# A change to a kernel

A Trainium2 kernel in raw Bass. Each change is traced through the code before it is run; then its result is given, and at the end why.

## The inputs

From the reference program:

~~~python
D_MODEL = 1024
BATCH = 1
SEQ = 256
DEPTH = 1
HEAD_DIM = 64
SWA_Q_HEADS = 8
SWA_KV_HEADS = 2
SWA_GROUP = SWA_Q_HEADS // SWA_KV_HEADS
WINDOW = 128
FOX_HEADS = 4
MLA_HEADS = 4
MLA_Q_RANK = 256
MLA_KV_RANK = 128
MLA_NOPE_DIM = 64
MLA_ROPE_DIM = 32
MLA_V_DIM = 64
ROPE_THETA = 10000.0
REL_BUCKETS = 32
REL_MAX_DIST = 128
D_FF = 2816
CONV_WIDTH = 3
Q_BLOCK = 128
EPS = 1e-6
NEG_INF = -1e30
SWA_WIDTH = SWA_Q_HEADS * HEAD_DIM
FOX_WIDTH = FOX_HEADS * HEAD_DIM
MLA_WIDTH = MLA_HEADS * MLA_V_DIM
MIX_WIDTH = SWA_WIDTH + FOX_WIDTH + MLA_WIDTH
SWA_COLS = (SWA_Q_HEADS + 2 * SWA_KV_HEADS) * HEAD_DIM
FOX_COLS = 3 * FOX_HEADS * HEAD_DIM + FOX_HEADS
MLA_COLS = MLA_Q_RANK + MLA_KV_RANK + MLA_ROPE_DIM
IN_COLS = SWA_COLS + FOX_COLS + MLA_COLS
MLA_QK_DIM = MLA_NOPE_DIM + MLA_ROPE_DIM
DEPTH_2 = 2
N_SB_HEADS = 8
N_MOBA_HEADS = 8
N_ATT_HEADS = N_SB_HEADS + N_MOBA_HEADS
ATT_W = N_ATT_HEADS * HEAD_DIM
SB_QBLOCK = 128
MOBA_BLOCK = 256
MOBA_TOPK = 3
NEG = -1e30
def setup_inputs(seed=0):
    out = dict(first_inputs(seed))
    for name, value in second_inputs(seed + 1).items():
        if name != "x":
            out[name + "_2"] = value
    return out
def setup_inputs(seed=0):
    import zlib
    import numpy as np
    out = dict(_drawn_inputs(seed))
    spreads = {}
    factors = {'swa_sinks': 3.27, 'conv_b': 2.961, 'ret_gn_2': 4.108}
    for name, (base, spread) in spreads.items():
        noise = np.random.default_rng([zlib.crc32(name.encode()), seed]).standard_normal(out[name].shape)
        drawn = base * np.exp(spread * noise) if base else spread * noise
        out[name] = __import__('jax').numpy.asarray(drawn.astype(out[name].dtype))
    for name, factor in factors.items():
        out[name] = (out[name] * factor).astype(out[name].dtype)
    return out
~~~

## The kernel

This version passes the check below. Parts that the changes do not touch are left out, as marked.

~~~python
import math
from contextlib import ExitStack
import concourse.bass as bass
import numpy as np
from concourse import mybir
F32 = mybir.dt.float32
F32R = mybir.dt.float32r
ACT = mybir.ActivationFunctionType
ALU = mybir.AluOpType
P = 128
S = 256
D = 1024
DT = D // P
# ... lines 14 to 16 left out
EPS = 1e-6
# ... lines 18 to 22 left out
BAND = 384
# ... lines 24 to 86 left out
    for at, steps_, f in ADA_STEPS:
# ... lines 88 to 101 left out
ARENA = 17152
ADA0 = ARENA - 2 * CHUNK
EARLY = [("y", 2048), ("sq", 2048)]
# ... lines 105 to 107 left out
FFN = EARLY + [("u", 1024), ("g", 512), ("hid", 512)]
ATT2 = [("q", 2048), ("k", 2048), ("v", 2048)] + TAB2 + [("z", 384 * 8), ("s", 1152)]
RET = [("q", 2048), ("k", 2048), ("v", 4096)] + TAB3 + [("inner", 1536), ("t", 2048), ("sq", 1024), ("g", 2048), ("rb", S)]
# ... lines 111 to 143 left out
ROW_STAGE = {FFNPRE: 0, L0: 1}
# ... lines 145 to 154 left out
    at = 0
# ... lines 156 to 164 left out
MLA_OUT, SWA_OUT, FOX_OUT = range(3)
# ... lines 166 to 169 left out
def build(nc, dram):
    ctx = ExitStack()
    with ctx:
        def sb(name, n, dt=F32, parts=P):
            return ctx.enter_context(nc.sbuf_tensor(name, [parts, n], dt))
        def sem(name):
            return ctx.enter_context(nc.semaphore(name))
# ... lines 177 to 184 left out
        ident, ones = sb("ident", P), sb("ones", S)
# ... lines 186 to 189 left out
        stat, warm, row_stat = sb("stat", 32), sb("warm", 16), sb("row_stat", 32)
# ... lines 191 to 195 left out
        cond_silu = arena[:, ADA0 - D:ADA0]
        ada_raw = [arena[:, ADA0 + i * CHUNK:ADA0 + (i + 1) * CHUNK] for i in range(2)]
        def parts(table, end=ADA0 - D):
# ... lines 199 to 204 left out
        e0, a1, ff, a2, rt = parts(EARLY), parts(ATT1), parts(FFN), parts(ATT2), parts(RET, ARENA)
# ... lines 206 to 211 left out
        mix_rows = arena[:, ADA0:ADA0 + 2 * D]
        kn_at = sum(n for _, n in ATT1[:[name for name, _ in ATT1].index("kn")])
        kn_and_v = arena[:, kn_at + S:kn_at + 3 * S]
        a1["mixed"], a1["sq"] = (arena[:, ADA0 + 2 * D + i * RING * S:ADA0 + 2 * D + (i + 1) * RING * S] for i in range(2))
        def col(name, j, n=1, rows=P):
            o = COLS[name][0]
            return cols[0:rows, o + j:o + j + n]
        psum = [ctx.enter_context(nc.psum_tensor(f"psum{i}", [P, 512], F32)) for i in range(8)]
        lin, sco, tra, att = psum[0:2], psum[2:4], psum[4:6], psum[6:8]
        ssum = sco[0][:, 0:6]
        turned, side = tra, att[1]
        def sums_bank(i):
            return {LATENT: side, FFNPRE: att[0], L0: att[0]}.get(i, sco[0])[:, 0:6]
        def spread_bank(i, g):
            return {LATENT: side, FFNPRE: att[1], L0: att[1]}.get(i, sco[1])[:, g * S:(g + 1) * S]
        x_in = [sem(f"x_in{i}") for i in range(2)]
        cols_in, tab1_in, tab2_in, tab3_in = (sem(n) for n in ("cols_in", "tab1_in", "tab2_in", "tab3_in"))
        onehot_in, ident_in, band_out, bias_in, y_out = sem("onehot_in"), sem("ident_in"), sem("band_out"), sem("bias_in"), sem("y_out")
        raw_in = [sem(f"raw_in{i}") for i in range(RAW_SLOTS)]
        hi_ready, split_ready, half_done = sem("hi_ready"), sem("split_ready"), sem("half_done")
        row_done = sem("row_done")
        lin_free = [sem(f"lin_free{i}") for i in range(2)]
# ... lines 234 to 239 stand in the diff
        mix_part, mla_scaled, swa_left, row_y = (sem(n) for n in ("mix_part", "mla_scaled", "swa_left", "row_y"))
        ada_in = [sem(f"ada_in{i}") for i in range(2)]
        ada_sum, ada_out, cond_in, cond_ready = (sem(n) for n in ("ada_sum", "ada_out", "cond_in", "cond_ready"))
        ones_filled, band_ps, band_ready = sem("ones_filled"), sem("band_ps"), sem("band_ready")
        sq_ready, ssum_ready, pre_added = sem("sq_ready"), sem("ssum_ready"), sem("pre_added")
        ms_ready, root_ready = sem("ms_ready"), sem("root_ready")
        diag_ready, rbc_ready, t_ready = sem("diag_ready"), sem("rbc_ready"), sem("t_ready")
        hh_ready, h_tiles, x_tiles = sem("hh_ready"), sem("h_tiles"), sem("x_tiles")
        odd_tiles = sem("odd_tiles")
        first_in, first_hi, first_lo = sem("first_in"), sem("first_hi"), sem("first_lo")
        gain_ready, z_shift_hi, z_shift_lo, z_hh, z_tiles = (sem(n) for n in ("gain_ready", "z_shift_hi", "z_shift_lo", "z_hh", "z_tiles"))
        rbc_copied, first_left, settled, first_products = (sem(n) for n in ("rbc_copied", "first_left", "settled", "first_products"))
        sq_added, busy_ready = sem("sq_added"), sem("busy_ready")
        x_gains, pool_tiles, rbc_twin = sem("x_gains"), sem("pool_tiles"), sem("rbc_twin")
        dve_chain, act_chain = sem("dve_chain"), sem("act_chain")
        rot_ready, rot_done, f_in, f_ln, f_ready = (sem(n) for n in (
            "rot_ready", "rot_done", "f_in", "f_ln", "f_ready"))
        scores, scores_read, exps, probs, trans, trans_out, pv, att_out, o_hi, o_tiles = (sem(n) for n in (
            "scores", "scores_read", "exps", "probs", "trans", "trans_out", "pv", "att_out", "o_hi", "o_tiles"))
        z_ready, z_masked, z_neg, z_exp, z_ln, lm_ready, z_sum, z_sticks, stick = (sem(n) for n in (
            "z_ready", "z_masked", "z_neg", "z_exp", "z_ln", "lm_ready", "z_sum", "z_sticks", "stick"))
        conv_in, conv_tap, gelu_ready, hid_ready, hid_hh, hid_tiles = (sem(n) for n in (
            "conv_in", "conv_tap", "gelu_ready", "hid_ready", "hid_hh", "hid_tiles"))
        ret_rot, ret_s, ret_inner, v_centred, ret_o, ret_sq, ret_added, ret_ssum, ret_ms, ret_root, ret_diag, ret_rbc = (
            sem(n) for n in ("ret_rot", "ret_s", "ret_inner", "v_centred", "ret_o", "ret_sq", "ret_added", "ret_ssum", "ret_ms",
                             "ret_root", "ret_diag", "ret_rbc"))
        ret_t, ret_y, ret_hh, ret_tiles, ret_first = (sem(n) for n in ("ret_t", "ret_y", "ret_hh", "ret_tiles", "ret_first"))
# ... lines 267 to 287 left out
        NORM = {
            PRE: (x[:, :], e0["sq"], e0["y"], lambda k: col("pre", k), no_shift, hh, hl),
            LATENT: (a1["lat"], a1["s"], a1["lat"], lambda k: col("qlat", k) if k < 2 else col("kvlat", 0), no_shift, hid_hi, hid_lo),
            FFNPRE: (x[:, :], e0["sq"], e0["y"], lambda k: col("ffnpre", k), no_shift, hh, hl),
            FINAL: (x[:, :], e0["sq"], e0["y"], lambda k: col("final", k), None, None, None),
        }
        for i, layer, which in ((L0, 0, 0), (L0F, 0, 3), (L1, 1, 0), (L1F, 1, 3)):
            NORM[i] = (x[:, :], e0["sq"], e0["y"],
# ... lines 296 to 377 left out
        def ret_bank(h):
            return (tra, att)[h % 2]
        ret_rbc_of = lambda h: sco[1][:, h % 2 * S:h % 2 * S + S]
        def of_head(ap, n):
            return ap[:, n * 384:(n + 1) * 384]
        stick_bank = lambda n: (sco + tra)[n % 4][:, 0:384]
        def start_bank(ph, c, b):
            first = (sco, tra) if ph.name in ("up", "qkv") else (tra, att)
            return first[c][b] if c < 2 else lin[(ph.unit0 + 3 + b) % 2]
        SPARE = {"up": {5: att[0], 6: att[1]}, "gu0": {5: sco[0], 6: sco[1]}, "gu1": {5: sco[0], 6: sco[1]}}
        def spare(ph, c):
            return c in SPARE.get(ph.name, {})
        def bank_of(ph, c):
            return SPARE[ph.name][c] if spare(ph, c) else lin[(ph.unit0 + c) % 2]
        def row_bank(ph, r, n):
            return lin[(ph.unit0 + n) % 2] if r else sco[n]
        def row_of(r, n):
            return e0["y"][:, r * D + n * 512:r * D + (n + 1) * 512]
        def mix_row(r, n):
            return mix_rows[:, r * D + n * 512:r * D + (n + 1) * 512]
# ... lines 398 to 400 left out
        def out_bank(first, r, n):
            return lin[out_unit(first, r, n) % 2] if r == 0 or first == OUT_MLA else sco[n]
# ... lines 403 to 405 left out
        def ring(p):
            return slice(p % RING * S, (p % RING + 1) * S)
        def out_ready(eng, c, first, r, n):
            if (r, n) == (1, 1):
                eng.wait_ge(half_done, 2 * (PH["w_out"].chunk0 + c + 1))
            else:
# ... lines 412 to 418 stand in the diff
        block = ctx.enter_context(nc.Block())
        @block.sync
        def _(sp):
            for k in (0, DT // 2):
                cut = slice(k * S, (k + DT // 2) * S)
                sp.dma_start(x[:, cut], dram["x"][:, cut]).then_inc(x_in[2 * k // DT], 16)
            sp.dma_start(ident[:, :], dram["ident"]).then_inc(ident_in, 16)
# ... lines 426 to 443 left out
            def phase(ph):
# ... lines 445 to 462 left out
                steps(sp, ph.n, *{"up": (10, 0), "gu0": (12, 1), "dn0": (6, 0), "gu1": (18, 0)}.get(ph.name, (4, 0)), one)
# ... lines 464 to 471 left out
            for k in range(0, DT, 2):
# ... lines 473 to 477 left out
                sp.dma_start(dram["out"][:, cut], e0["y"][:, cut]).then_inc(y_out, 16)
            sp.wait_ge(y_out, 16 * DT // 2)
        @block.gpsimd
        def _(pool):
            added = [0]
            def add_squares(i):
                sq, k0 = NORM[i][1], 0
                for n in NORM_GROUPS[i]:
                    acc = sq[:, k0 * S:(k0 + 1) * S]
                    for k in range(k0 + 1, k0 + 1 + additions(i, n)):
# ... lines 488 to 490 left out
                        nc.gpsimd.tensor_tensor(acc, acc, sq[:, k * S:(k + 1) * S], ALU.add).then_inc(sq_added, 1)
# ... lines 492 to 512 left out
            def odd_rest(k):
                cut = slice(k * S, (k + 1) * S)
                pool.wait_ge(hh_ready, k + 1)
                nc.gpsimd.tensor_tensor(h_lo[:, cut], e0["y"][:, cut], h_hi[:, cut].bitcast(F32), ALU.subtract).then_inc(odd_tiles, 1)
# ... lines 517 to 535 left out
            for i in range(len(NORM_GROUPS)):
# ... lines 537 to 542 left out
                if i == L1:
                    for h in range(RET_H):
# ... lines 545 to 548 left out
                        nc.gpsimd.tensor_tensor(rt["sq"][:, 0:S], rt["sq"][:, 0:S], rt["sq"][:, S:2 * S], ALU.add).then_inc(ret_added, 1)
                if i == FFNPRE:
                    steps(pool, PH["up"].n, 2, 1, hidden)
                if i == FINAL:
                    pool.wait_ge(x_gains, DT)
                    pool.wait_ge(rbc_copied, len(DEFERRED) + 1)
                    for k in range(FINAL_SPLIT, DT):
                        cut = slice(k * S, (k + 1) * S)
                        nc.gpsimd.tensor_tensor(e0["y"][:, cut], e0["y"][:, cut], e0["sq"][:, 0:S], ALU.mult).then_inc(pool_tiles, 1)
        @block.scalar
        def _(act):
            chain = [0]
            def link(ins):
                chain[0] += 1
                ins.then_inc(act_chain, 1)
                act.wait_ge(act_chain, chain[0])
# ... lines 565 to 579 left out
            def square(i, k=0, n=1, src=None):
                to, at = NORM[i][1], slice(k * S, (k + n) * S)
                nc.scalar.activation(to[:, at], NORM[i][0][:, at] if src is None else src, ACT.Square).then_inc(sq_ready, n)
            def warm_root(i):
                nc.scalar.activation(warm[:, i:i + 1], ones[:, 0:1], ACT.Sqrt)
            def root(i):
                n = 2 * len(NORM_GROUPS[i])
                act.wait_ge(ms_ready, nth(i))
                nc.scalar.activation(stat[:, 6:6 + n], stat[:, 0:n], ACT.Sqrt).then_inc(root_ready, 1)
# ... lines 589 to 607 left out
            nc.scalar.activation(e0["sq"][:, 4 * S:6 * S], x[:, 4 * S:6 * S], ACT.Square).then_inc(sq_ready, 4)
# ... lines 609 to 615 left out
            nc.scalar.activation(band, tra[0][0:8, 0:BAND], ACT.Copy).then_inc(band_ready, 1)
# ... lines 617 to 644 left out
            def square_pair(p):
                act.wait_ge(att_out, p + 1)
                nc.scalar.activation(hid_hi[:, mix_cut(p)], a1["mixed"][:, ring(p)], ACT.Identity, scale=col("group", PAIR_TILE[p]))\
# ... lines 648 to 655 left out
            def scale_mla():
                act.wait_ge(mix_fac, 1)
                units_done(act, out_unit(OUT_SWA, 0, 0))
                for r in range(2):
                    nc.scalar.activation(mix_rows[:, r * D:(r + 1) * D], mix_rows[:, r * D:(r + 1) * D], ACT.Identity,
                                         scale=mix_factor(MLA_OUT, r)).then_inc(mla_scaled, 1)
            def mix_roots(first):
                at, n = 32 * first, 2 if first else 4
                act.wait_ge(mix_ms, first + 1)
                nc.scalar.activation(mix_stat[:, at + 6:at + 6 + n], mix_stat[:, at:at + n], ACT.Sqrt).then_inc(mix_root, 1)
            def leave_features(c, to, scale=1.0):
                act.wait_ge(half_done, 2 * (c + 1))
                bank = lin[UNIT_OF[c] % 2]
                leave(nc.scalar.activation(to, bank[:, 0:to.shape[1]], ACT.Copy, scale=scale), UNIT_OF[c])
# ... lines 670 to 677 left out
            square(LATENT, 0, 3)
# ... lines 679 to 697 left out
            def leave_latent(u, *todo):
# ... lines 699 to 702 left out
                for to, a, b, scale in todo:
                    ins = nc.scalar.activation(to, lin[u % 2][:, a:b], ACT.Copy, scale=scale)
# ... lines 705 to 719 left out
            link(nc.scalar.activation(g, side[:, 0:S], ACT.Identity, bias=col("fbias", 0)))
            link(nc.scalar.activation(a, g, ACT.Abs))
            nc.scalar.activation(a, a, ACT.Exp, scale=-1.0).then_inc(f_in, 1)
# ... lines 723 to 751 left out
            warm_root(GROUP)
            mix_roots(0)
            square_pair(7)
            scale_mla()
            mix_roots(1)
            hi(out0 + 3)
# ... lines 758 to 765 stand in the diff
                        else:
                            unit = out_unit(OUT_FOX, r, n)
                            act.wait_ge(lin_free[unit % 2], unit // 2 + 1)
# ... lines 769 to 796 stand in the diff
                    act.wait_ge(half_done, 2 * (ph.chunk0 + c + 1) - int(c == 2 and b == 0))
                    ins = nc.scalar.activation(settled_chunk(i, c)[:, b * ZW:b * ZW + n], start_bank(ph, c, b)[:, 0:n], ACT.Copy)
                    if b == 0:
                        ins.then_inc(first_left, 1)
                    else:
                        leave(ins, ph.unit0 + c)
            def start_deferred(i):
                ph = PH[AHEAD[i]]
                if i in ROW_STAGE:
                    hi(ph.chunk0 + 2, ahead=0)
                root(i)
                if i in ROW_STAGE:
# ... lines 809 to 812 left out
                if i in ROW_STAGE:
# ... lines 814 to 852 left out
            def conv_start(step):
# ... lines 854 to 857 left out
                for s in range(2):
                    ins = nc.scalar.activation(
                        ff["u"][:, 512 * (j % 2) + S * s:512 * (j % 2) + S * s + S],
                        bank_of(ph, j)[:, S * s:S * s + S], ACT.Identity,
                        scale=at_col(step.n(lambda c: cw + 88 + 2 * (c - 1) + s)),
                        bias=at_col(step.n(lambda c: cb + 2 * (c - 1) + s)))
                ins.then_inc(conv_in, 1)
            def conv_settled(c):
# ... lines 866 to 868 left out
                for b in range(2):
                    ins = nc.scalar.activation(ff["u"][:, 512 * (c % 2) + S * b:512 * (c % 2) + S * b + S], settled_tile(FFNPRE, c, b),
                                               ACT.Identity, scale=at_col(cw + 88 + 2 * c + b), bias=at_col(cb + 2 * c + b))
# ... lines 872 to 950 left out
            def round_pair(j):
                act.wait_ge(pv, HEADS1 + 2 * j + 2)
                nc.scalar.activation(hid_hi[:, j * S:(j + 1) * S], att[(PAIRS1 + j) % 2][:, 0:S], ACT.Copy).then_inc(o_hi, 1)
# ... lines 954 to 961 left out
            def copy_moba(p):
                for h in range(2):
                    act.wait_ge(trans, HEADS1 + 2 * p + h + 1)
                    nc.scalar.activation(turned2(p, h), tra[h][:, 0:384], ACT.Copy).then_inc(trans_out, 1)
# ... lines 966 to 1069 left out
            def by_final_gain(k):
                cut = slice(k * S, (k + 1) * S)
                nc.scalar.activation(e0["y"][:, cut], x[:, cut], ACT.Identity, scale=col("final", k)).then_inc(x_gains, 1)
# ... lines 1073 to 1122 left out
            for c in range(4, ph.n + 1):
# ... lines 1124 to 1129 left out
                if at_rstd(c) is not None:
# ... lines 1131 to 1133 left out
                    nc.scalar.activation(st[:, 6:8], st[:, 0:2], ACT.Sqrt).then_inc(ret_root, 1)
# ... lines 1135 to 1157 left out
            nc.scalar.activation(e0["sq"][:, 0:S], tra[0][:, 0:S], ACT.Copy).then_inc(rbc_copied, 1)
        @block.tensor
        def _(pe):
# ... lines 1161 to 1230 left out
            def keep_busy(n, bank=tra[1]):
                for _ in range(n):
                    nc.tensor.matmul(bank[:, 0:S], busy[:, 0:P], busy[:, :], start=True, stop=True)
            def sums(i, wait=0, bank=tra[1], first=True, last=True):
                sq, k0, added = NORM[i][1], 0, gathered_before(i)
                keep_busy(wait, bank)
# ... lines 1237 to 1263 left out
            def norm(i, wait=8, chain=14, bank=tra[1]):
# ... lines 1265 to 1278 left out
            nc.tensor.matmul(tra[0][0:8, 0:BAND], col("rel", 0, 8, BUCKETS + 1), onehot, start=True, stop=True).then_inc(band_ps, 1)
# ... lines 1280 to 1380 left out
            def rotate_keys():
# ... lines 1382 to 1384 left out
                rotate(tra[0], a1["perm"], a1["kr"]).then_inc(rot_ready, 1)
# ... lines 1386 to 1434 left out
            def turn_gates():
                for r in range(2):
                    ins = nc.tensor.matmul(side[:, r * P:(r + 1) * P], a1["gate"][:, S + r * P:S + r * P + P], ident[:, :],
# ... lines 1438 to 1456 left out
            def out_piece(c, first, r, n, ks=(0, 1)):
# ... lines 1458 to 1466 left out
                for k in ks:
# ... lines 1468 to 1470 left out
                    w = slice(k * D + n * 512, k * D + (n + 1) * 512)
# ... lines 1472 to 1506 left out
            def by_rows(ph, c):
# ... lines 1508 to 1514 left out
                for k, r, n in order:
                    if k not in seen:
                        seen.add(k)
# ... lines 1518 to 1521 left out
                    bank, w = row_bank(ph, r, n), slice(k * D + n * 512, k * D + (n + 1) * 512)
                    t = (2 * c + k) * S + r * P
                    nc.tensor.matmul(bank[:, :], hid_hi[:, t:t + P], whi[:, w], start=c == 0 and k == 0, stop=False, skip_group_check=True)
                    nc.tensor.matmul(bank[:, :], hid_lo[:, t:t + P], whi[:, w], start=False, stop=False, skip_group_check=True)
                    ins = nc.tensor.matmul(bank[:, :], hid_hi[:, t:t + P], wlo[:, w], start=False, stop=last and k == 1, skip_group_check=True)
                    if r == 1 and n == 1:
                        ins.then_inc(half_done, 1)
                    elif last and k == 1:
# ... lines 1530 to 1549 stand in the diff
                whi, wlo = weights(ph.chunk0 + c, Step(c), ph)
                cut2, blocks, half_at = ph.halves(c)[1][0] // P, 2 * DT, 0
                order = [(b, k) for b in range(2) for k in range(DT)]
                if c == 0:
                    order.sort(key=lambda o: o[1])
                for n, (b, k) in enumerate(order):
# ... lines 1556 to 1569 left out
            def deferred_phase(name, i, sums_at, rhs=None, k0=lambda c: 0, spread_at=0):
# ... lines 1571 to 1574 left out
                start_chunk(ph, 0, i, {} if i in ROW_STAGE else hooks)
                start_chunk(ph, 1, i, {spread_at: lambda: spread(i), **(hooks if i in ROW_STAGE else {})})
# ... lines 1577 to 1625 left out
            def rotate_heads(r):
# ... lines 1627 to 1629 left out
                nc.tensor.matmul(att[r % 2][:, :], a2["perm"], rotated(r), start=True, stop=True).then_inc(rot_ready, 1)
            def pair_values(j, weights_of):
# ... lines 1632 to 1635 left out
                for kt in range(2):
                    for h in range(2):
                        v, pT, o = v2[:, kt, HD * (2 * j + h):HD * (2 * j + h) + HD], weights_of(h), att[(PAIRS1 + j) % 2][HD * h:HD * h + HD, 0:S]
# ... lines 1639 to 1651 left out
            def moba_scores(p):
# ... lines 1653 to 1657 left out
                for m in range(2):
                    for h in range(2):
                        q, k = half(a2["q"], PAIRS_SB + p, h), half(a2["k"], PAIRS_SB + p, h)
                        if m == 0:
                            nc.tensor.matmul(sco[h][:, P:384], q[:, P:S], k, start=True, stop=False, skip_group_check=True)
                        else:
                            nc.tensor.matmul(sco[h][:, 0:P], q[:, 0:P], k[:, 0:P], start=False, stop=True, skip_group_check=True)\
                                .then_inc(scores, 1)
            def moba_turn(p):
# ... lines 1667 to 1669 left out
                for h in range(2):
                    for m in range(3):
                        ins = nc.tensor.transpose(tra[h][:, m * P:(m + 1) * P], pair_of2(p, h)[:, m * P:(m + 1) * P], ident[:, :])
                    ins.then_inc(trans, 1)
            def run(*todo):
                def now():
                    for stage, n in todo:
# ... lines 1677 to 1729 left out
            def ret_scores(h):
                out = sco[h % 2]
# ... lines 1732 to 1787 left out
        def _(dve):
            chain = [0]
            def link(ins):
                chain[0] += 1
                ins.then_inc(dve_chain, 1)
                dve.wait_ge(dve_chain, chain[0])
            tt, stt, ts = nc.vector.tensor_tensor, nc.vector.scalar_tensor_tensor, nc.vector.tensor_scalar
            def lo(chunk, step=None, ph=None, ahead=None):
# ... lines 1796 to 1800 left out
                for half, (a, b) in enumerate(of.halves(c)):
# ... lines 1802 to 1804 left out
                    tt(w_lo[s][:, a:b], raw[chunk % RAW_SLOTS][:, a:b], w_hi[s][:, a:b].bitcast(F32), ALU.subtract)\
                        .then_inc(split_ready, 1)
            def rstd(i):
# ... lines 1808 to 1810 left out
                for g, nt in enumerate(sizes):
                    ins = ts(stat[:, 2 * g:2 * g + 2], sums_bank(i)[:, 2 * g:2 * g + 2], 1.0 / (nt * P), EPS, ALU.mult, ALU.add)
                ins.then_inc(ms_ready, 1)
                refine(root_ready, nth(i), stat, n)
# ... lines 1815 to 1818 left out
                for c in range(n):
                    ts(diag[:, c * P:(c + 1) * P], ident[:, :], stat[:, 24 + c:25 + c], -0.5, ALU.mult, ALU.mult).then_inc(diag_ready, 1)
            def refine(ready, count, st, n):
                m, r, a = st[:, 0:n], st[:, 12:12 + n], st[:, 18:18 + n]
                dve.wait_ge(ready, count)
                link(nc.vector.reciprocal(r, st[:, 6:6 + n]))
                link(tt(a, r, m, ALU.mult))
                link(tt(a, a, r, ALU.mult))
                link(stt(st[:, 24:24 + n], a, -3.0, r, ALU.add, ALU.mult))
            def scale_tile(i, k):
                src, _, tmp, gain_ = NORM[i][:4]
                cut = slice(k * S, (k + 1) * S)
                return stt(tmp[:, cut], src[:, cut], gain_(k), spread_bank(i, group_of(i, k)), ALU.mult, ALU.mult)
# ... lines 1832 to 1839 left out
            def tiles_of(i):
                _, _, tmp, _, shift, hi_, lo_ = NORM[i]
                def rest_of(k):
                    cut = slice(k * S, (k + 1) * S)
                    dve.wait_ge(hh_ready, tiles_before(i) + k + 1)
                    if shift(k) is None:
                        ins = tt(lo_[:, cut], tmp[:, cut], hi_[:, cut].bitcast(F32), ALU.subtract)
                    else:
                        ins = stt(lo_[:, cut], tmp[:, cut], shift(k), hi_[:, cut].bitcast(F32), ALU.add, ALU.subtract)
# ... lines 1849 to 1851 left out
                        rest_of(k)
                    if i == PRE and k in (1, 3):
                        first_quarter(2 + k // 2)
                scale_tiles(i, then)
            def norm_h(i, meanwhile=None):
                rstd(i)
# ... lines 1858 to 1865 stand in the diff
                        ins.then_inc(row_copied, 1)
                    else:
# ... lines 1868 to 1885 stand in the diff
                        rest_of(k - 1)
                rest_of(DT - 1)
            def piece(step, f):
                slot = f(step.j) % 2
                sums, o = ada_sums[:, 2 * slot:2 * slot + 2], COLS["ada_b"][0]
                dve.wait_ge(ada_in[slot], step.n(lambda c: 16 * (f(c) // 2 + 1)))
                for b in range(2):
                    w = ada_raw[slot][:, b * D:(b + 1) * D]
                    ins = nc.vector.tensor_tensor_reduce(w, w, cond_silu, 1.0, 0.0, ALU.mult, ALU.add, sums[:, b:b + 1])
                ins.then_inc(ada_sum, 1)
                dve.wait_ge(ada_sum, step.n(lambda c: f(c) + 1))
                tt(mod[:, bass.ds(step.n(lambda c: 2 * f(c)), 2)], sums, cols[:, bass.ds(step.n(lambda c: o + 2 * f(c)), 2)],
                   ALU.add).then_inc(ada_out, 1)
# ... lines 1899 to 1902 left out
            sq = e0["sq"]
            dve.wait_ge(x_in[1], 16)
            link(tt(sq[:, 1536:2048], x[:, 1536:2048], x[:, 1536:2048], ALU.mult))
            dve.wait_ge(sq_ready, 2)
            link(tt(sq[:, 0:512], sq[:, 0:512], sq[:, 1536:2048], ALU.add))
            dve.wait_ge(sq_ready, 4)
            tt(sq[:, 0:512], sq[:, 0:512], sq[:, 512:1024], ALU.add).then_inc(pre_added, 1)
            dve.wait_ge(x_in[0], 16)
            def first_quarter(q):
                dve.wait_ge(hi_ready if q % 2 else first_hi, q // 2 + 1)
                tt(w_lo[0][:, q * 512:(q + 1) * 512], raw[0][:, q * 512:(q + 1) * 512], w_hi[0][:, q * 512:(q + 1) * 512].bitcast(F32),
# ... lines 1914 to 1919 left out
            def rotary(n, tile, cos, sin, nt):
                dve.wait_ge(rot_ready, n + 1)
                rot = ROT_BANK[n][:, 0:nt * S]
                link(tt(v3(tile, nt), v3(tile, nt), over(cos, nt), ALU.mult))
                tmp = ROT_TMP[n]
                link(tt(v3(tmp, nt), v3(rot, nt), over(sin, nt), ALU.mult))
                tt(tile, tile, tmp, ALU.add).then_inc(rot_done, 1)
            ROT_BANK = [tra[0], side] + att + att
            ROT_TMP = [a1["f_q"], a1["f_k"]] + [a2["rot"]] * 4
            def score_pair(p):
                for h in range(2):
# ... lines 1931 to 1937 left out
                    nc.vector.tensor_tensor_reduce(s[:, 0:P], sco[h][:, 0:P], head["bias"][0], 1.0, first, ALU.add, ALU.max, top[:, 0:1])
                    link(nc.vector.tensor_tensor_reduce(s[:, P:384], sco[h][:, P:384], head["bias"][1], 1.0, first, ALU.add, ALU.max,
                                                        top[:, 1:2]))
                    ts(pair_stats(p, "neg")[:, 2 * h:2 * h + 2], top, -1.0, None, ALU.mult).then_inc(scores_read, 1)
            def weigh_pair(p):
                dve.wait_ge(exps, 2 * p + 2)
                total, part = pair_stats(p, "sum"), pair_stats(p, "part")
                if heads1[2 * p]["sink"] is not None:
                    total = pair_stats(p, "total")
                    link(tt(total, pair_stats(p, "sum"), pair_stats(p, "sink"), ALU.add))
                link(nc.vector.reciprocal(part, total))
                s = v3(pair_of(a1["s"], p), 2)
                for at, block in ((slice(0, P), 0), (slice(P, 384), 1)):
                    parts_ = part[:, block:4:2].unsqueeze(2).to_broadcast([P, 2, at.stop - at.start])
                    ins = tt(s[:, :, at], s[:, :, at], parts_, ALU.mult)
                ins.then_inc(probs, 2)
            def pair_to_mixed(p):
# ... lines 1955 to 1957 left out
                nc.vector.tensor_copy(a1["mixed"][:, ring(p)], att[0][:, 0:S]).then_inc(att_out, 1)
            def mixed_rest(p):
                dve.wait_ge(mix_hh, p + 1)
                stt(hid_lo[:, mix_cut(p)], a1["mixed"][:, ring(p)], col("group", PAIR_TILE[p]), hid_hi[:, mix_cut(p)].bitcast(F32),
                    ALU.mult, ALU.subtract).then_inc(mix_tiles, 1)
            def mix_means(groups):
                dve.wait_ge(mix_sum, 8 if FOX_OUT in groups else 6)
                for j, g in enumerate(groups):
                    at = 32 * (g == FOX_OUT) + 2 * j
                    ins = ts(mix_stat[:, at:at + 2], side[:, 2 * g:2 * g + 2], 1.0 / (len(MIX_GROUPS[g]) * P), EPS, ALU.mult, ALU.add)
                ins.then_inc(mix_ms, 1)
            def mix_factors(first):
                at, n = 32 * first, 2 if first else 4
                refine(mix_root, first + 1, mix_stat[:, at:at + 32], n)
                ts(mix_stat[:, at + 28:at + 28 + n], mix_stat[:, at + 24:at + 24 + n], -0.5, None, ALU.mult).then_inc(mix_fac, 1)
# ... lines 1973 to 1978 stand in the diff
                        leave(ins, out_unit(first, r, n))
                    else:
                        ins.then_inc(swa_left if g == SWA_OUT else row_y, 1)
            lo(LAT1)
            lo(KA)
            dve.wait_ge(cond_ready, 1)
# ... lines 1985 to 2020 left out
            link(stt(a, g, 0.0, a, ALU.min, ALU.subtract))
            link(nc.vector.tensor_tensor_scan(g, ones[:, :], a, 0.0, ALU.mult, ALU.add))
# ... lines 2023 to 2029 left out
            ts(a1["f_q"], g, col("fsel", 0), col("fsel", 1), ALU.mult, ALU.add)
            ts(a1["f_k"], g, col("fsel", 2), col("fsel", 3), ALU.mult, ALU.add).then_inc(f_ready, 1)
# ... lines 2032 to 2058 left out
            def gain(i):
# ... lines 2060 to 2063 left out
                stt(gscale[:, 8 * n:8 * n + 8], mod[:, at:at + 8], 1.0, col("norms2", 8 * n, 8), ALU.add, ALU.mult).then_inc(gain_ready, 1)
                dve.wait_ge(gain_ready, n + 1)
            def shift_rest(i, part=0):
                dve.wait_ge(z_shift_hi, z_parts_before(i) + part + 1)
                tt(z_shift(i, 1, part), shifts(i, part), z_shift(i, 0, part).bitcast(F32), ALU.subtract).then_inc(z_shift_lo, 1)
            def norm_deferred(i):
# ... lines 2070 to 2073 left out
                if i in ROW_STAGE:
# ... lines 2075 to 2077 left out
                def scale(k):
                    cut = slice(k * S, (k + 1) * S)
                    stt(tmp[:, cut], x[:, cut], gain_(k), rbc_copy(i), ALU.mult, ALU.mult).then_inc(t_ready, 1)
                def rest_of(k):
                    cut = slice(k * S, (k + 1) * S)
                    dve.wait_ge(hh_ready, tiles_before(i) + k + 1)
                    if shift(k) is None:
                        ins = tt(lo_[:, cut], tmp[:, cut], hi_[:, cut].bitcast(F32), ALU.subtract)
                    else:
                        ins = stt(lo_[:, cut], tmp[:, cut], shift(k), hi_[:, cut].bitcast(F32), ALU.add, ALU.subtract)
                    ins.then_inc(h_tiles, 1)
                at = {1: [(3, 0)], 3: [(3, 1)], 6: [(4, 0)]} if i in ROW_STAGE else {1: [(2, 0)], 3: [(2, 1)], 4: [(3, 0), (3, 1)], 6: [(4, 0)]}
                scale(0)
                for k in range(DT):
                    if k + 1 < DT:
                        scale(k + 1)
                    rest_of(k)
                    for c, part in at.get(k, ()):
# ... lines 2096 to 2190 left out
            def stick_mask(n):
                dve.wait_ge(z_ready, n + 1)
                tt(of_head(a2["z"], n), stick_bank(n), a2["strict"], ALU.add).then_inc(z_masked, 1)
            def stick_negative(n):
                dve.wait_ge(z_masked, n + 1)
                z = of_head(a2["z"], n)
                stt(of_head(a2["e"], n), z, -1.0, z, ALU.mult, ALU.min).then_inc(z_neg, 1)
            def stick_softplus(n):
                dve.wait_ge(z_ln, n + 1)
                e = of_head(a2["e"], n)
                stt(e, of_head(a2["z"], n), 0.0, e, ALU.max, ALU.add).then_inc(lm_ready, 1)
            def stick_rest(n):
                dve.wait_ge(z_sum, n + 1)
                tt(of_head(a2["z"], n), stick_bank(n), of_head(a2["z"], n), ALU.add).then_inc(z_sticks, 1)
            def rotate_heads(r):
                rotary(2 + r, rotated(r), a2["cos"], a2["sin"], 2)
            def pair_to_split(j):
                dve.wait_ge(o_hi, j + 1)
                cut = slice(j * S, (j + 1) * S)
                tt(hid_lo[:, cut], att[(PAIRS1 + j) % 2][:, 0:S], hid_hi[:, cut].bitcast(F32), ALU.subtract).then_inc(o_tiles, 1)
            def score_moba(p):
                for h in range(2):
# ... lines 2213 to 2219 left out
                    ts(pair_stats(p, "neg")[:, 2 * h:2 * h + 2], top, -1.0, None, ALU.mult).then_inc(scores_read, 1)
# ... lines 2221 to 2293 left out
            def swiglu(ph, base, i):
# ... lines 2295 to 2305 left out
                for c in range(DEFERRED_CHUNKS):
# ... lines 2307 to 2312 left out
                    stt(ff["hid"][:, cut], settled_tile(i, c, 1), shift_sum(i, c, 1), ff["g"][:, cut], ALU.add, ALU.mult).then_inc(first_products, 1)
# ... lines 2314 to 2344 left out
            def ret_rotary(c):
# ... lines 2346 to 2362 left out
                tt(to[:, 1, :], to[:, 1, :], rot[:, 0, :], ALU.add).then_inc(ret_rot, 1)
# ... lines 2364 to 2375 left out
            def ret_rstd(h):
                st = ret_stat[:, 32 * (h % 2):32 * (h % 2) + 32]
                dve.wait_ge(ret_ssum, h + 1)
                ts(st[:, 0:2], ssum[:, 0:2], 1.0 / RET_DV, GN_EPS, ALU.mult, ALU.add).then_inc(ret_ms, 1)
# ... lines 2380 to 2384 left out
                for r in range(2):
                    ts(diag[:, r * P:(r + 1) * P], ident[:, :], st[:, 24 + r:25 + r], -0.5, ALU.mult, ALU.mult).then_inc(ret_diag, 1)
# ... lines 2387 to 2396 left out
            def ret_gate(h):
# ... lines 2398 to 2406 left out
                for m in range(2):
                    to = slice((4 * h + 2 * m) * S, (4 * h + 2 * m) * S + 512)
                    dve.wait_ge(ret_hh, 2 * h + m + 1)
                    tt(hid_lo[:, to], t[:, 512 * m:512 * m + 512], hid_hi[:, to].bitcast(F32), ALU.subtract).then_inc(ret_tiles, 2)
# ... lines 2411 to 2450 left out
            for k in range(0, FINAL_SPLIT, 2):
                dve.wait_ge(x_gains, k + 2)
                y = v3(e0["y"][:, k * S:(k + 2) * S], 2)
                tt(y, y, over(spread_bank(FINAL, 0), 2), ALU.mult).then_inc(x_tiles, 2)
# ... lines 2455 to 2460 left out
    earlier = (key < query).astype(f32)
# ... lines 2462 to 2504 left out
def lay_out(i):
# ... lines 2506 to 2556 left out
    at = [D * part + D // 2 * kind for kind in range(2) for part in range(2)]
# ... lines 2558 to 2569 left out
    def rows(v):
        return np.concatenate([v, np.zeros((P - v.shape[0], v.shape[1]), f32)], 0)
    turn = np.arange(P)[:, None] % 32
# ... lines 2573 to 2586 left out
def program(nc, arrays):
# ... lines 2588 to 2590 left out
    rows = nc.dram_tensor("band_rows", (P, 8 * BAND), F32, kind="Internal")
# ... lines 2592 to 2603 left out
~~~

## The check

Each version is built for the chip and then run in the instruction-level simulator with its race detector on. The run must end, and the outputs must be finite and agree with the reference within bounds. A version can fail by a data race, a semaphore race, a deadlock, NaN or inf, wrong values, a read of memory that it has not written, or a refusal by the build. The simulator fills memory that was never written with NaN and refuses most reads of bytes that still belong to an earlier tile.

## Change 1, to the kernel above

~~~diff
--- before.py
+++ after.py
@@ -234,6 +234,7 @@
         mla_units, v_rows, gate_turned = sem("mla_units"), sem("v_rows"), sem("gate_turned")
         rows_done, row_sq, row_copied, row_ms, row_root, row_diag, row_turned, row_x = (sem(n) for n in (
             "rows_done", "row_sq", "row_copied", "row_ms", "row_root", "row_diag", "row_turned", "row_x"))
+        row_factor = sem("row_factor")
         settled_conv, settled_qk = sem("settled_conv"), sem("settled_qk")
         mix_sq, mix_sum, mix_ms, mix_root, mix_fac, mix_hh, mix_tiles = (sem(n) for n in (
             "mix_sq", "mix_sum", "mix_ms", "mix_root", "mix_fac", "mix_hh", "mix_tiles"))
@@ -412,7 +413,9 @@
                 eng.wait_ge(mix_part, (1 if first == OUT_MLA else 4 if first == OUT_SWA else 7) + 2 * r + n)
         mix_factor = lambda g, r: mix_stat[:, 32 * (g == FOX_OUT) + 28 + 2 * (g == SWA_OUT) + r:32 * (g == FOX_OUT) + 29 + 2 * (g == SWA_OUT) + r]
         def turned_rows(k):
-            return (tra + att)[k // 2][:, k % 2 * S:k % 2 * S + S]
+            bank, at = ((tra[0], 0), (tra[1], 0), (tra[1], S), (att[0], 0), (att[0], S), (att[1], 0), (att[1], S), (tra[0], S))[k]
+            return bank[:, at:at + S]
+        TURN_ENDS = (0, 2, 4, 6, 7)
         row_diag_of = lambda r: diag[:, (4 + r) * P:(5 + r) * P]
         def rotated(r):
             return a2["q" if r < 2 else "k"][:, (4 + r % 2 * 2) * S:(6 + r % 2 * 2) * S]
@@ -758,8 +761,16 @@
             def round_shift(i, part=0):
                 act.wait_ge(gain_ready, (L0, L0F, L1, L1F).index(i) + 1)
                 nc.scalar.activation(z_shift(i, 0, part), shifts(i, part), ACT.Copy).then_inc(z_shift_hi, 1)
+            def row_roots(stage, r):
+                act.wait_ge(row_ms, 2 * stage + r + 1)
+                nc.scalar.activation(row_stat[:, 6 + r:7 + r], row_stat[:, r:r + 1], ACT.Sqrt).then_inc(row_root, 1)
+            def first_diag(stage):
+                act.wait_ge(row_factor, stage + 1)
+                nc.scalar.activation(row_diag_of(0), ident[:, :], ACT.Identity, scale=row_stat[:, 24:25]).then_inc(row_diag, 1)
             def mix_squares(ph):
                 for r in range(2):
+                    if r:
+                        row_roots(0, 0)
                     for n in range(2):
                         if r:
                             act.wait_ge(row_y, n + 1)
@@ -769,28 +780,32 @@
                         at = 28 + 2 * n + r
                         nc.scalar.activation(e0["sq"][:, (2 * r + n) * 512:(2 * r + n + 1) * 512], mix_row(r, n), ACT.Square,
                                              scale=D ** -0.5, accum_out=row_stat[:, at:at + 1]).then_inc(row_sq, 1)
-                act.wait_ge(row_ms, 1)
-                nc.scalar.activation(row_stat[:, 6:8], row_stat[:, 0:2], ACT.Sqrt).then_inc(row_root, 1)
+                first_diag(0)
+                row_roots(0, 1)
             def row_squares(ph, i):
                 stage = ROW_STAGE[i]
                 for r in range(2):
+                    if r:
+                        row_roots(stage, 0)
                     for n in range(2):
                         if r == 1 and n == 1:
+                            first_diag(stage)
                             act.wait_ge(half_done, 2 * (ph.chunk0 + ph.n))
                         else:
                             act.wait_ge(rows_done, 2 * r + n + 1)
                         at = 28 + 2 * n + r
                         nc.scalar.activation(e0["sq"][:, (2 * r + n) * 512:(2 * r + n + 1) * 512], row_bank(ph, r, n)[:, :], ACT.Square,
                                              scale=D ** -0.5, accum_out=row_stat[:, at:at + 1]).then_inc(row_sq, 1)
-                act.wait_ge(row_ms, stage + 1)
-                nc.scalar.activation(row_stat[:, 6:8], row_stat[:, 0:2], ACT.Sqrt).then_inc(row_root, 1)
+                row_roots(stage, 1)
                 leave(nc.scalar.activation(row_of(1, 1), row_bank(ph, 1, 1)[:, :], ACT.Copy), ph.unit0 + 1)
             def rows_by_gains(i):
+                squares = {1: (0,), 2: (1,), 4: (2,), 5: (3,), 7: (4, 5, 6, 7)}
                 for k in range(DT):
                     act.wait_ge(row_x, DT * ROW_STAGE[i] + k + 1)
                     cut = slice(k * S, (k + 1) * S)
                     nc.scalar.activation(z_cut(i, k, 0), x[:, cut], ACT.Identity, scale=gains(i, k)).then_inc(z_hh, 1)
-                    square(i, k)
+                    for n in squares.get(k, ()):
+                        square(i, n)
             def leave_first(ph, i, c, tiles=(0, 1)):
                 n = z_width(i)
                 for b in tiles:
@@ -1530,20 +1545,28 @@
                         ins.then_inc(rows_done, 1)
             def turn_rows(ph, i):
                 stage = ROW_STAGE[i]
-                keep_busy(18, att[1])
+                rows = mix_rows if stage == 0 else e0["y"]
+                def turn(k, r):
+                    return nc.tensor.matmul(turned_rows(k)[:, r * P:(r + 1) * P], rows[:, r * D + k * P:r * D + (k + 1) * P],
+                                            row_diag_of(r), start=True, stop=True)
+                if stage == 0:
+                    keep_busy(14, att[1])
+                else:
+                    pe.wait_ge(row_copied, 2)
+                pe.wait_ge(row_diag, 2 * stage + 1)
+                for k in range(DT):
+                    turn(k, 0)
+                if stage:
+                    keep_busy(4, sco[0])
                 units_done(pe, ph.unit0 + ph.units)
                 if stage == 0:
                     pe.wait_ge(row_y, 2)
-                else:
-                    pe.wait_ge(row_copied, 2)
-                rows = mix_rows if stage == 0 else e0["y"]
+                pe.wait_ge(row_diag, 2 * stage + 2)
                 for k in range(DT):
-                    for r in range(2):
-                        if k == 0:
-                            pe.wait_ge(row_diag, 2 * stage + r + 1)
-                        ins = nc.tensor.matmul(turned_rows(k)[:, r * P:(r + 1) * P], rows[:, r * D + k * P:r * D + (k + 1) * P],
-                                               row_diag_of(r), start=True, stop=True)
-                    if k % 2:
+                    if k == DT - 1:
+                        pe.wait_ge(row_x, DT * stage + 1)
+                    ins = turn(k, 1)
+                    if k in TURN_ENDS:
                         ins.then_inc(row_turned, 1)
             turn_rows(PH["w_out"], FFNPRE)
             def start_chunk(ph, c, i, hooks={}):
@@ -1858,8 +1881,25 @@
                 if meanwhile:
                     meanwhile()
                 tiles_of(i)
+            def row_mean(stage, r):
+                dve.wait_ge(row_sq, 4 * stage + 2 * (r + 1))
+                stt(row_stat[:, r:r + 1], row_stat[:, 28 + r:29 + r], EPS, row_stat[:, 30 + r:31 + r], ALU.add, ALU.add).then_inc(row_ms, 1)
+            def row_rstd(stage, r):
+                m, s, a, f = (row_stat[:, at + r:at + r + 1] for at in (0, 12, 18, 24))
+                dve.wait_ge(row_root, 2 * stage + r + 1)
+                link(nc.vector.reciprocal(s, row_stat[:, 6 + r:7 + r]))
+                link(stt(a, s, -0.5, m, ALU.mult, ALU.mult))
+                link(tt(a, a, s, ALU.mult))
+                ins = stt(f, a, 1.5, s, ALU.add, ALU.mult)
+                if r == 0:
+                    ins.then_inc(row_factor, 1)
+                else:
+                    link(ins)
             def row_copies(ph, i):
                 for r, n in ((0, 0), (0, 1), (1, 0)):
+                    if r:
+                        row_mean(ROW_STAGE[i], 0)
+                        row_rstd(ROW_STAGE[i], 0)
                     dve.wait_ge(row_sq, 4 * ROW_STAGE[i] + 2 * r + n + 1)
                     ins = nc.vector.tensor_copy(row_of(r, n), row_bank(ph, r, n)[:, :])
                     if r == 0:
@@ -1868,18 +1908,18 @@
                         leave(ins, ph.unit0)
             def row_residual(ph, i, gain_):
                 stage = ROW_STAGE[i]
-                dve.wait_ge(row_sq, 4 * (stage + 1))
-                stt(row_stat[:, 0:2], row_stat[:, 28:30], EPS, row_stat[:, 30:32], ALU.add, ALU.add).then_inc(row_ms, 1)
-                refine(row_root, stage + 1, row_stat, 2)
-                for r in range(2):
-                    ts(row_diag_of(r), ident[:, :], row_stat[:, 24 + r:25 + r], -0.5, ALU.mult, ALU.mult).then_inc(row_diag, 1)
+                if stage == 0:
+                    row_rstd(0, 0)
+                row_mean(stage, 1)
+                row_rstd(stage, 1)
+                ts(row_diag_of(1), ident[:, :], row_stat[:, 25:26], 1.0, ALU.mult, ALU.mult).then_inc(row_diag, 1)
                 def rest_of(k):
                     dve.wait_ge(z_hh, DT * deferred_before(i) + k + 1)
                     stt(z_cut(i, k, 1), x[:, k * S:(k + 1) * S], gains(i, k), z_cut(i, k, 0).bitcast(F32), ALU.mult, ALU.subtract)\
                         .then_inc(z_tiles, 1)
                 for k in range(DT):
-                    if k % 2 == 0:
-                        dve.wait_ge(row_turned, DT // 2 * stage + k // 2 + 1)
+                    if k == 0 or k - 1 in TURN_ENDS:
+                        dve.wait_ge(row_turned, len(TURN_ENDS) * stage + (k + 3) // 2 - k // 7)
                     cut = slice(k * S, (k + 1) * S)
                     stt(x[:, cut], turned_rows(k), gain_(k), x[:, cut], ALU.mult, ALU.add).then_inc(row_x, 1)
                     if k:
@@ -1973,6 +2013,8 @@
                 dve.wait_ge(mix_fac, first + 1)
             def add_rows(c, first, r, g):
                 for n in range(2):
+                    if (c, r, n) == (3, 1, 1):
+                        row_mean(0, 0)
                     out_ready(dve, c, first, r, n)
                     ins = stt(mix_row(r, n), out_bank(first, r, n)[:, :], mix_factor(g, r), mix_row(r, n), ALU.mult, ALU.add)
                     if r == 0:
~~~

### Trace

1. The hunks in order.
- New semaphore `row_factor`.
- `turned_rows(k)` is remapped: tile 0 is tra[0] at 0, tiles 1 and 2 are tra[1], 3 and 4 att[0], 5 and 6 att[1], and tile 7 is tra[0] at S. `TURN_ENDS = (0, 2, 4, 6, 7)` is added.
- ScalarE: `row_roots` takes one row block at a time, `first_diag` builds diagonal 0, and both are placed inside `mix_squares` and `row_squares`. `rows_by_gains` groups its squares.
- TensorE: `turn_rows` turns all r = 0 pieces first, then all r = 1 pieces, with `row_turned` raised at `TURN_ENDS` and a `row_x` wait before the last piece.
- VectorE: `row_mean`, `row_rstd`, the early calls in `row_copies`, the rewritten `row_residual` with a new `row_turned` count, and `row_mean(0, 0)` in `add_rows`.

2. `row_stat` columns. For row block r, `row_mean` writes column r from 28+r and 30+r. The accumulators go to `28 + 2 * n + r`, so r = 0 has 28 and 30, and r = 1 has 29 and 31. The sums match. `row_roots` writes 6+r; `row_rstd` writes 12+r, 18+r and 24+r. No columns overlap. The factor is (1.5 − 0.5·m·s²)·s, a Newton step for the reciprocal root. The old form was (m·s² − 3)·s times −0.5, which is the same number, so the scale 1.0 for diagonal 1 is right.

3. Can stage 0 hang? ScalarE squares r = 0, giving row_sq 2, then waits for row_ms 1. VectorE raises that in `row_mean(0, 0)`, reached at `(c, r, n) == (3, 1, 1)`, needing only row_sq 2. ScalarE then needs row_y 1 and 2, both raised by `add_rows` without a further ScalarE result shown. Next `first_diag(0)` needs row_factor 1, raised by `row_rstd(0, 0)`, which needs row_root 1, already raised. VectorE's `row_mean(0, 1)` needs row_sq 4, raised before `first_diag`. Then row_ms 2 lets `row_roots(0, 1)` raise row_root 2. No cycle. The call sites of `add_rows` are left out, so the (3, 1, 1) trip rests on unseen lines.

4. Can stage 1 hang? Row_sq reaches 6 after r = 0. `row_copies` copies (0,0) and (0,1), then `row_mean(1, 0)` waits for 6 and raises row_ms 3. ScalarE raises row_root 3, and squares (1,0) to row_sq 7. VectorE's `row_rstd` raises row_factor 2, then waits for 7. ScalarE's `first_diag(1)` waits for 2 and goes on to (1,1), row_sq 8. `row_residual` raises row_ms 4, then row_root 4 follows. No cycle.

5. `row_diag` now has two writers: does that make a wait ambiguous? ScalarE raises the odd value and VectorE the even. VectorE's increment comes after its wait for `2 * stage + r + 1` on row_root with r = 1, and ScalarE issues that root after `first_diag`. The Trainium skill's page on the TensorEngine gives ScalarE a strict FIFO queue, so diagonal 0 is complete first. Increments are ordered.

6. TensorE's early r = 0 turns. In stage 0 they need mix_rows of r = 0: row_diag 1 follows row_factor, which VectorE raises after its adds. In stage 1 they need `row_of(0, n)`: `pe.wait_ge(row_copied, 2)` covers both copies. `keep_busy(4, sco[0])` overwrites `row_bank(ph, 0, 0)`; row_copied 2 follows the copy and its wait on the square, so the bank's readers are done. For r = 1, units_done, row_y 2 and row_diag 2 stand ahead as before.

7. Does the two-pass fill lose data? Each turn is one matmul with `start=True, stop=True`; the skill's PSUM page says `first_mm` clears bits, not data. Columns 0..127 of a half survive the later write of 128..255, and nothing accumulates.

8. Grouped squares: {1: 0, 2: 1, 4: 2, 5: 3, 7: 4..7}. All eight tiles appear, each at a k not below itself, after a row_x wait for k+1. Complete.

9. Now the new `row_turned` counts. TensorE increments after turn(k, 1) for k = 0, 2, 4, 6, 7, so the values in stage 0 are:
- 1 means tile 0 is ready.
- 2 means through tile 2.
- 3 means through tile 4.
- 4 means through tile 6.
- 5 means tile 7 too.

VectorE waits at k = 0, 1, 3, 5, 7 for `(k + 3) // 2 - k // 7`:
- k = 0: 3//2 − 0 = 1, right.
- k = 1: 4//2 = 2, right for tiles 1 and 2.
- k = 3: 6//2 = 3, right for 3 and 4.
- k = 5: 8//2 = 4, right for 5 and 6.
- k = 7: 10//2 − 1 = 4, while tile 7 needs 5.

So the wait at k = 7 repeats the one already met at k = 5. In stage 1 it is 5 + 4 = 9, where 10 is needed.

10. Does another edge order turn(7, 1) before VectorE's tile 7 read? TensorE issues turn(7, 1) after `pe.wait_ge(row_x, DT * stage + 1)`, so after VectorE's first product only. VectorE's remaining trips wait on row_turned up to 4 and on z_hh in `rest_of`. ScalarE raises z_hh in `rows_by_gains` after row_x alone, and its squares wait on nothing from TensorE. The increment to 4 belongs to turn(6, 1), issued before turn(7, 1), and says nothing about it. Hence the write of tra[0] columns 384..511 and the read `turned_rows(7)` of columns 256..511 are unordered.

The usual timing favours TensorE: six products of VectorE lie between row_x 1 and k = 7, so values would probably come out right. The order is still unproved, and both accesses touch the same bank and the same bytes.

11. Does the row_x wait itself hang? Row_x 1 needs row_turned 1, raised at k = 0 before it. No hang. Tile 0's read of tra[0] is fenced from turn(7, 1) by it. The pair of tile 7 is the one left open.

12. Weighing: counts, columns, diagonals and liveness close on the printed lines. The one fault is the tile 7 wait, one short in both stages, leaving a TensorE write and a VectorE read of tra[0] without any ordering. A happens-before detector reports it on every schedule, in stage 0 first. Wrong values or a hang are less likely. The forecast is a data race.

Verdict before the run: it fails with a data race (chance of passing: 4 in 100).

### Result

The version failed with a data race.

~~~text
PsumBankConflict: PSUM bank conflict (core 0): DVE READ(psum4) and the earlier PE WRITE(psum4) both use PSUM bank 4, partitions 0-31, and nothing orders them: the earlier instruction is PE instruction #719 and engine DVE is only synchronized with PE instructions through #718.
Prior Instruction I-3814 :  PE Matmult wait:S[row_x]>=1 out=[dt.float32@psum4_set+384:[[512, 128], [1, 128]]] in=[dt.float32@diag_set+640:[[768, 128], [1, 128]], dt.float32@arena_set+14976:[[17152, 128], [1, 128]]] start_tensor_calc=True stop_tensor_calc=True tile_size=(128, 128) tile_position=(0, 0)  update:S[row_turned]++1
Current Instruction I-11338 : DVE TensorScalarPtr wait:S[row_turned]>=4 out=[dt.float32@x_set+1792:[[2048, 128], [1, 256]]] in=[dt.float32@psum4_set+256:[[512, 128], [1, 256]], dt.float32@cols_set+26:[[392, 128], [1, 1]], dt.float32@x_set+1792:[[2048, 128], [1, 256]]] op0=AluOpType.mult reverse0=False op1=AluOpType.add reverse1=False apply_transpose=False is_tensor_scalar_addr=False is_scalar_tensor_tensor=True is_tensor_tensor_scan=False negate_second_output=False  update:S[row_x]++1
~~~

## Trying a fix

Steps 9 and 10 found this. The read carries DVE's `row_turned` >= 4 and covers psum4 from 256, tile 7 in stage 0; PE #719 writes psum4+384, `turn(7, 1)`. DVE is synchronized only through #718. The subtraction `- k // 7` drops the fifth increment, in stage 1 too.

~~~diff
--- before.py
+++ after.py
@@ -1920,5 +1920,5 @@
                 for k in range(DT):
                     if k == 0 or k - 1 in TURN_ENDS:
-                        dve.wait_ge(row_turned, len(TURN_ENDS) * stage + (k + 3) // 2 - k // 7)
+                        dve.wait_ge(row_turned, len(TURN_ENDS) * stage + (k + 3) // 2)
                     cut = slice(k * S, (k + 1) * S)
                     stt(x[:, cut], turned_rows(k), gain_(k), x[:, cut], ALU.mult, ALU.add).then_inc(row_x, 1)
~~~

The waits at k = 0, 1, 3, 5, 7 become 1, 2, 3, 4, 5, and 6 to 10 in stage 1, matching the five increments of `TURN_ENDS`. The fifth comes from `turn(7, 1)`, which needs only the first `row_x` of its stage, raised before VectorE stops at k = 7, so no cycle appears. The remaining risk is the remapped banks against left-out later matmuls, such as the sums in att[0], whose waits are not printed. Chance of passing: 92 in 100.

The patched version passed the check.

The pass confirms that the patched wait orders `turn(7, 1)` before the read of tile 7, and that the new counts bring no deadlock; the patched version was not run on a chip. The patch cures the fault. It gives up no part of the change: the earlier waits keep their values, and the last waits for just the matmul it needs. The same line serves both stages, and no other printed place needs mending. The forecast's risk over left-out later matmuls was a guess and did not show.

## Why change 1 failed

The deciding rule, from the code and the message: a reader's wait must reach the increment of the matmul that fills its bytes, or of a later one, unless another edge orders the read after that matmul. Before the change tiles 2j and 2j + 1 shared a bank, TensorE raised `row_turned` after each odd k, and VectorE's wait of `k // 2 + 1` at each even k covered both tiles in either stage.

On a chip nothing enforces that order either. The Trainium skill's PSUM page says such an overlap in one bank and quadrant raises `PSUM_COLLISION` and gives wrong reads; a late matmul would leave stale columns. Whether timing would hide it on a chip was not tested.

The trace in hindsight. Steps 9 and 10 decided it: step 9 by the count, in both stages, and step 10 by naming the pair of accesses and finding no other edge between them. The pass of the patched version also bears out step 11 and the liveness found in steps 3 and 4.

Step 3 rested on left-out `add_rows` call sites, as it said. Step 5 took completion order from a page that states a strict FIFO queue, so that closure was an inference; its lines also stand in the patched version, which the simulator accepted. The runs showed no second fault.

To carry over. When increments are placed at irregular loop indices and the consumer's wait is a closed formula, evaluate the formula at every waiting trip, the last included, against the increment of the instruction that fills the bytes read. In PSUM, also check each matmul that writes other columns of the same bank and quadrant: it must be ordered before the read or after it, as `row_x` orders `turn(7, 1)` after the read of tile 0. A producer released early for that last piece, as by `row_x` here, gives no order in the other direction.
